# A change to a kernel

A Trainium2 kernel in Tile. Each change is traced through the code before it is run; then its result is given, and at the end why.

## The inputs

From the reference program:

~~~python
D_MODEL = 1024
BATCH = 1
SEQ = 1024
DEPTH = 2
N_A = DEPTH // 2
N_B = DEPTH - N_A
N_META = 16
A_EXPAND = 128
A_HEADS = D_MODEL // A_EXPAND
A_DV = D_MODEL // A_HEADS
A_CHUNK = 64
B_HEADS = 16
B_HDIM = D_MODEL // B_HEADS
Q_BLOCK = 128
FG_BIAS_INIT = 2.0
D_FF = ((8 * D_MODEL // 3 + 63) // 64) * 64
CONV_W = 3
EPS = 1e-6
kernel_name = "yoco_hgrn2_fox_hybrid"
_drawn_inputs = setup_inputs
def setup_inputs(seed: int = 0) -> dict:
    key = jax.random.key(seed)
    ks = jax.random.split(key, 16)
    D = D_MODEL
    def nrm(k, shape, scale):
        return jax.random.normal(k, shape, jnp.float32) * scale
    return {
        "x": nrm(ks[0], (BATCH, SEQ, D), 1.0),
        "meta_tokens": nrm(ks[1], (N_META, D), 1.0),
        "norm_gains": 1.0 + nrm(ks[2], (DEPTH, 4, D), 0.05),
        "a_w_in": nrm(ks[3], (N_A, D, 4 * D), D ** -0.5),
        "a_lb_logits": nrm(ks[4], (N_A + 1, D), 0.1),
        "a_head_norm": 1.0 + nrm(ks[5], (N_A, D), 0.05),
        "a_w_out": nrm(ks[6], (N_A, D, D), D ** -0.5),
        "kv_norm": 1.0 + nrm(ks[7], (D,), 0.05),
        "kv_w": nrm(ks[8], (D, 2 * D + B_HEADS), D ** -0.5),
        "fg_b": FG_BIAS_INIT + nrm(ks[9], (B_HEADS,), 0.1),
        "b_w_q": nrm(ks[10], (N_B, D, D), D ** -0.5),
        "b_w_out": nrm(ks[11], (N_B, D, D), D ** -0.5),
        "ffn_w_up": nrm(ks[12], (DEPTH, D, 2 * D_FF), D ** -0.5),
        "ffn_conv": nrm(ks[13], (DEPTH, CONV_W, 2 * D_FF), CONV_W ** -0.5),
        "ffn_w_down": nrm(ks[14], (DEPTH, D_FF, D), D_FF ** -0.5),
    }
def setup_inputs(seed=0):
    import zlib
    import numpy as np
    out = dict(_drawn_inputs(seed))
    spreads = {}
    factors = {}
    for name, (base, spread) in spreads.items():
        noise = np.random.default_rng([zlib.crc32(name.encode()), seed]).standard_normal(out[name].shape)
        drawn = base * np.exp(spread * noise) if base else spread * noise
        out[name] = __import__('jax').numpy.asarray(drawn.astype(out[name].dtype))
    for name, factor in factors.items():
        out[name] = (out[name] * factor).astype(out[name].dtype)
    return out
~~~

## The kernel

This version passes the check below. Lines that stand in the diff are not repeated here, as marked.

~~~python
from contextlib import ExitStack
import concourse.bass as bass
import concourse.tile as tile
from concourse import mybir
from concourse.masks import make_identity
from concourse._compat import with_exitstack
F32 = mybir.dt.float32
F32R = mybir.dt.float32r
BF16 = mybir.dt.bfloat16
I8 = mybir.dt.int8
U32 = mybir.dt.uint32
AF = mybir.ActivationFunctionType
ALU = mybir.AluOpType
AX = mybir.AxisListType
PSUM = bass.MemoryType.PSUM
P = 128
D = 1024
KT = D // P
NMETA = 16
SEQ = 1024
T = NMETA + SEQ
HEADS = 8
CH = 64
NPAIR = SEQ // (2 * CH)
DFF = 2752
FT = (DFF + P - 1) // P
EPS = 1e-6
BLK_A = [(0, 348), (348, 346), (694, 346)]
BLK_B = [(14, 342), (356, 342), (698, 342)]
# ... lines 30 to 38 stand in the diff
    nc = tc.nc
    A, V, G, PE = nc.scalar, nc.vector, nc.gpsimd, nc.tensor
    cst = ctx.enter_context(tc.tile_pool(name="cst", bufs=1))
    ar = ctx.enter_context(tc.tile_pool(name="ar", bufs=1))
    sm = ctx.enter_context(tc.tile_pool(name="sm", bufs=1))
    ps = ctx.enter_context(tc.tile_pool(name="ps", bufs=1, space=PSUM))
    cnt = [0]
    def nm(s):
        cnt[0] += 1
        return f"{s}_{cnt[0]}"
    def unit(i, name, dt=F32):
# ... lines 50 to 57 stand in the diff
    make_identity(nc, ident)
    ones = cst.tile([P, P], F32, name="ones")
    V.memset(ones, 1.0 / D)
    eps = cst.tile([P, 1], F32, name="eps")
    V.memset(eps, EPS)
    gsb = cst.tile([P, 9, KT], F32, name="gsb")
    nc.sync.dma_start(gsb, gains)
    hg = cst.tile([P, KT], F32, name="hg")
    nc.sync.dma_start(hg, head_g)
    lb2 = cst.tile([P, 2, KT], F32, name="lb2")
    nc.sync.dma_start(lb2, lbl)
    cw = cst.tile([P, 2, 2 * FT - 1, 3], F32, name="cw")
    nc.sync.dma_start(cw, convw)
    lmx = cst.tile([P, KT], F32, name="lmx")
    V.tensor_max(lmx, lb2[:, 0], lb2[:, 1])
    for j in range(2):
        V.tensor_sub(lb2[:, j], lb2[:, j], lmx)
    A.activation(lb2, lb2, AF.Exp)
    V.tensor_add(lmx, lb2[:, 0], lb2[:, 1])
    V.reciprocal(lmx, lmx)
    V.tensor_mul(lmx, lb2[:, 0], lmx)
    fa = cst.tile([P, KT], F32, name="fa")
    V.tensor_scalar(fa, lmx, -0.5, 0.5, ALU.mult, ALU.add)
    nfa = cst.tile([P, KT], F32, name="nfa")
    V.tensor_scalar(nfa, fa, -1.0, None, ALU.mult)
    fb = cst.tile([P, KT], F32, name="fb")
    V.tensor_add(fb, fa, lmx)
    def split(hi, lo, src):
        A.copy(hi, src)
        V.tensor_sub(lo, src, f(hi))
    class Weights:
        def __init__(self, raws, slots):
            self.raws, self.slots, self.r, self.s = raws, slots, 0, 0
        def load(self, parts, name):
            raw = unit(self.raws[self.r % len(self.raws)], "raw")
            self.r += 1
            a, b = self.slots[self.s % len(self.slots)]
# ... lines 95 to 102 stand in the diff
            r3 = lambda raw: raw[:, :D].rearrange("p (k c) -> p k c", c=P)
            raw, wh, wl = self.load(
                lambda raw: [(r3(raw)[:, :, i * n:(i + 1) * n], w[:, c0:c0 + n].rearrange("(k p) c -> p k c", p=P))
                             for i, c0 in enumerate(c0s)], name)
            if gain is not None:
                G.tensor_mul(r3(raw), r3(raw), gain.unsqueeze(2).to_broadcast([P, KT, P]))
            with tc.high_priority(offset=OFF):
                split(wh[:, :D], wl[:, :D], raw[:, :D])
            return lambda kt: (wh[:, kt * P:(kt + 1) * P], wl[:, kt * P:(kt + 1) * P])
        def rows(self, w, r0, n=P, name="w"):
            raw, wh, wl = self.load(lambda raw: [(raw[:n, :D], w[r0:r0 + n, :])], name)
            with tc.high_priority(offset=OFF):
                split(wh[:n, :D], wl[:n, :D], raw[:n, :D])
            return lambda ot: (wh[:n, ot * P:(ot + 1) * P], wl[:n, ot * P:(ot + 1) * P])
    def mm3(pt, pairs, sl):
        n = len(pairs)
        for j, ((wh, wl), (xh, xl)) in enumerate(pairs):
            PE.matmul(pt, wh, xh[:, sl], start=(j == 0), stop=False)
            PE.matmul(pt, wh, xl[:, sl], start=False, stop=False)
            PE.matmul(pt, wl, xh[:, sl], start=False, stop=(j == n - 1))
    def proj(w, x, blocks, tag="pj"):
        for t0, n in blocks:
            pt = psum(tag)[:, :n]
            sl = slice(t0, t0 + n)
            mm3(pt, [(w(kt), x[kt]) for kt in range(KT)], sl)
# ... lines 128 to 145 stand in the diff
    def post(acc, m, sl, gpost, res, keep, pre=None):
        n = sl.stop - sl.start
        r1 = rstd_of(acc)
# ... lines 149 to 155 stand in the diff
            dst = keep(kt, sl)
            nc.sync.dma_start(dst, mk[:, n - dst.shape[-1]:])
            if pre is not None:
                split_gain(pre[1][kt], mk, pre[0], kt, sl)
                acc = sumsq(acc, mk)
        if pre is not None:
            rstd_of(acc, pre[2][:, sl])
    def split_gain(x, src, g, kt, sl):
        xh, xl = x[0][:, sl], x[1][:, sl]
        if g is None:
            return split(xh, xl, src)
        g = gsb[:, g, kt:kt + 1]
        A.mul(xh, src, g)
        V.scalar_tensor_tensor(xl, src, g, f(xh), ALU.mult, ALU.subtract)
    def dump(us, sl=slice(0, T)):
        dv = dbg.rearrange("(k p) t -> p k t", p=P)
        for kt in range(KT):
# ... lines 173 to 192 stand in the diff
    V.memset(smask[:, NMETA:T].rearrange("p (c t) -> p c t", t=CH)[:, :, 0:1], 0.0)
    cmask = cst.tile([P, 4, P], I8, name="cmask")
    G.memset(cmask, 1)
    G.affine_select(cmask, cmask, pattern=[[0, 4], [1, P]], compare_op=ALU.is_ge, fill=0, base=0, channel_multiplier=-1)
    V.memset(cmask[0:CH, :, CH:P], 0)
    at = unit(44, "at")
    G.memset(at, 0.0)
    ssb = cst.tile([P, NPAIR + 1], F32, name="ssb")
    V.memset(ssb, 1.0)
    o_u = [None] * HEADS
    t3 = lambda u: u[:, :D].rearrange("p (j v) -> p j v", v=P)
    pr = lambda j: slice(NMETA + j * P, NMETA + (j + 1) * P)
    def head(h):
        s_u = unit(33, "s")
        lf = unit(34, "lf")
        b_u = unit(35, "b")
# ... lines 209 to 224 stand in the diff
        V.tensor_scalar(s_u, s_u, nfa[:, hs], fa[:, hs], ALU.mult, ALU.add)
        V.tensor_tensor_scan(b_u, smask, lf, 0.0, ALU.mult, ALU.add)
        V.tensor_sub(d_u[:, :NMETA], b_u[:, NMETA - 1:NMETA].to_broadcast([P, NMETA]), b_u[:, :NMETA])
        dv = d_u[:, NMETA:].rearrange("p (c t) -> p c t", t=CH)
        bv = b_u[:, NMETA:].rearrange("p (c t) -> p c t", t=CH)
        V.tensor_sub(dv, bv[:, :, CH - 1:CH].to_broadcast([P, 2 * NPAIR, CH]), bv)
        eb = lf
        A.activation(eb, b_u, AF.Exp)
        A.activation(b_u, b_u, AF.Exp, scale=-1.0)
        A.activation(d_u, d_u, AF.Exp)
        for pt, sl in proj(W.cols(w_in, [2 * D + h * P]), hn, BLK_A):
            V.tensor_mul(vT[:, sl], pt, r0[:, sl])
        V.tensor_mul(b_u, b_u, s_u)
        V.tensor_mul(d_u, d_u, s_u)
        ki, ko = b_u, d_u
# ... lines 240 to 246 stand in the diff
            PE.transpose(pm[:NMETA, :P], src[:, :NMETA], ident)
            A.copy(mt[:, j], pm[:NMETA, :P])
            for b4 in range(2):
                pt = psum("g")
                for j4 in range(4):
                    PE.transpose(pt[:, j4 * P:(j4 + 1) * P], src[:, pr(4 * b4 + j4)], ident)
                A.copy(dst[:, 4 * b4:4 * b4 + 4].rearrange("p j v -> p (j v)"), pt)
        decay = sm.tile([P, 2 * NPAIR + 1], F32, tag="decay", name=nm("decay"))
        V.tensor_copy(decay[:, 0:1], eb[:, NMETA - 1:NMETA])
        V.tensor_copy(decay[:, 1:], eb[:, NMETA:].rearrange("p (c t) -> p c t", t=CH)[:, :, CH - 1])
        pm = psum("g")
        PE.matmul(pm[:NMETA, :NMETA], ki[:, :NMETA], qi[:, :NMETA], start=True, stop=True)
        V.memset(am, 0.0)
        V.copy_predicated(am, cmask[:NMETA, 0, :NMETA], pm[:NMETA, :NMETA])
        for b4 in range(2):
            pt = psum("g")
            for j4 in range(4):
                s = pr(4 * b4 + j4)
                PE.matmul(pt[:, j4 * P:(j4 + 1) * P], ki[:, s], qi[:, s], start=True, stop=True)
            V.copy_predicated(at[:, 512 * b4:512 * b4 + 512], cmask.rearrange("p j c -> p (j c)"), pt)
        atv = t3(at)
        pm = psum("g")
        PE.matmul(pm[:, :P], mt[:, 1], mt[:, 0], start=True, stop=True)
# ... lines 270 to 276 stand in the diff
            if q4 == 0:
                pd = [psum("pd") for _ in range(2)]
                po = psum("po")
            oc = slice(q4 * P, (q4 + 1) * P)
            for c in range(2):
                if 2 * j + c < 15:
                    cs = slice(c * CH, (c + 1) * CH)
                    PE.matmul(pd[c][:, oc], kt_[cs, j], vt[cs, j], start=True, stop=True)
            PE.matmul(po[:, oc], atv[:, j], vt[:, j], start=True, stop=False)
            for c in range(2):
                n = 2 * j + c
                tk = slice(NMETA + n * CH, NMETA + (n + 1) * CH)
                PE.matmul(po[c * CH:(c + 1) * CH, oc], qi[:, tk], S[:, n % 8], start=False, stop=True)
                if n < 15:
                    V.scalar_tensor_tensor(S[:, (n + 1) % 8], S[:, n % 8], decay[:, n + 1:n + 2], pd[c][:, oc],
                                           ALU.mult, ALU.add)
# ... lines 293 to 299 stand in the diff
        A.activation(sq[:NMETA, 0], om, AF.Square)
        V.tensor_reduce(ss[:NMETA, NPAIR:], sq[:NMETA, 0], AX.X, ALU.add)
        A.activation(ss, ss, AF.Sqrt, scale=1.0 / P, bias=eps)
        V.reciprocal(ss, ss)
        V.tensor_mul(on, on, ss[:, :NPAIR].unsqueeze(2).to_broadcast([P, NPAIR, P]))
        V.tensor_scalar(om, om, ss[:NMETA, NPAIR:], None, ALU.mult)
        o_u[h] = unit(16 + h, f"o{h}")
        def out(pt, sl):
            V.scalar_tensor_tensor(o_u[h][:, sl], pt, hg[:, hs], sg[:, sl], ALU.mult, ALU.mult)
        pm = psum("g")
        PE.transpose(pm[:, :NMETA], om, ident[:NMETA, :NMETA])
        out(pm[:, :NMETA], slice(0, NMETA))
        for b4 in range(2):
            pt = psum("g")
            for j4 in range(4):
                PE.transpose(pt[:, j4 * P:(j4 + 1) * P], on[:, 4 * b4 + j4], ident)
            out(pt, slice(NMETA + 512 * b4, NMETA + 512 * b4 + 512))
    V.tensor_scalar(hg, hg, 0.5, None, ALU.mult)
    for h in range(HEADS):
        head(h)
    if stage == 1:
        return dump(o_u)
    def mixer_out(o, w, blocks, WW, oh, ol, mix, done):
        ou = [None] * KT
        def part(kts):
            ws = {}
            for kt in kts:
                ou[kt] = (unit(oh[kt], f"oh{kt}", F32R), unit(ol[kt], f"ol{kt}", F32R))
                a, b = blocks[0][0], blocks[-1][0] + blocks[-1][1]
                split(ou[kt][0][:, a:b], ou[kt][1][:, a:b], o(kt)[:, a:b])
                ws[kt] = WW.rows(w, kt * P)
            return ws
        ws = part(range(4))
        mx = [None] * KT
        for ot in range(KT):
            mx[ot] = unit(mix[ot], f"mix{ot}")
            for t0, n in blocks:
                pt, sl = psum("pj")[:, :n], slice(t0, t0 + n)
                mm3(pt, [(ws[kt](ot), ou[kt]) for kt in range(4)], sl)
                A.copy(mx[ot][:, sl], pt)
        ws = part(range(4, 8))
        for t0, n in blocks:
            sl = slice(t0, t0 + n)
            acc = None
            for ot in range(KT):
                pt = psum("pj")[:, :n]
                mm3(pt, [(ws[kt](ot), ou[kt]) for kt in range(4, 8)], sl)
                with tc.high_priority(offset=OFF):
                    V.tensor_add(mx[ot][:, sl], mx[ot][:, sl], pt)
# ... lines 349 to 356 stand in the diff
            XU[kt] = (unit(XS[2 * kt], f"xh{kt}", F32R), unit(XS[2 * kt + 1], f"xl{kt}", F32R))
        return XU[kt]
# ... lines 359 to 372 stand in the diff
    def ffn(l, blocks, x, r, WW, hid, accu, done):
# ... lines 374 to 381 stand in the diff
            else:
                G.tensor_copy(u[:, :2], last)
            A.activation(y, u[:, 2:], AF.Copy, scale=cw[:, l, j, 2:3])
            V.scalar_tensor_tensor(y, u[:, 1:n + 1], cw[:, l, j, 1:2], y, ALU.mult, ALU.add)
            V.scalar_tensor_tensor(y, u[:, :n], cw[:, l, j, 0:1], y, ALU.mult, ALU.add)
            nh = sm.tile([P, 2], F32, tag="halo", name=nm("halo"), bufs=12)
            G.tensor_copy(nh, u[:, n:])
            return y, nh
        def tile_up(j):
            c0, m = HID[j]
            hh, hl = (unit(i, f"h{j}", F32R) for i in hid[count["hid"] % len(hid)])
            count["hid"] += 1
            ws = [WW.cols(w_up[l], [c0]), WW.cols(w_up[l], [DFF + c0])] if m == P else [WW.cols(w_up[l], [c0, DFF + c0])]
            halo = [None, None]
            def block(t0, n):
                sl, y = slice(t0, t0 + n), []
                for i, w in enumerate(ws):
                    pt = psum("pj")[:, :n]
                    mm3(pt, [(w(kt), x[kt]) for kt in range(KT)], sl)
                    with tc.high_priority(offset=OFF):
# ... lines 402 to 408 stand in the diff
                V.tensor_mul(yv, yv, yg)
                split(hh[:m, sl], hl[:m, sl], yv)
            return (hh[:m], hl[:m]), block
        count = {"hid": 0}
        for ci, ch in enumerate(CHUNKS):
            if ci == 0:
                ups = [tile_up(j) for j in ch]
                for t0, n in blocks:
                    for _, block in ups:
                        block(t0, n)
                hs = [h_ for h_, _ in ups]
            else:
                hs = []
                for j in ch:
                    h_, block = tile_up(j)
                    for t0, n in blocks:
                        block(t0, n)
                    hs.append(h_)
            ws = [WW.rows(w_dn[l], *HID[j]) for j in ch]
            last = ci == len(CHUNKS) - 1
            for t0, n in blocks if last else [(None, None)]:
                acc = None
                for ot in range(KT):
                    if ci == 0:
                        acc_u[ot] = unit(accu[ot], f"acc{ot}")
                    for b0, bn in ([(t0, n)] if last else blocks):
                        sl = slice(b0, b0 + bn)
                        pt = psum("g")[:, :bn]
                        mm3(pt, [(w(ot), h_) for w, h_ in zip(ws, hs)], sl)
                        with tc.high_priority(offset=OFF):
                            if ci == 0:
                                A.copy(acc_u[ot][:, sl], pt)
                            else:
                                V.tensor_add(acc_u[ot][:, sl], acc_u[ot][:, sl], pt)
                            if last:
                                acc = sumsq(acc, acc_u[ot][:, sl])
                if last:
# ... lines 446 to 460 stand in the diff
    y = x2 = [xunits(kt) for kt in range(KT)]
    QT, NQ = 114, 9
    identb = cst.tile([P, QT], BF16, name="identb")
# ... lines 464 to 481 stand in the diff
                PE.matmul(pt[:64], wf[:, kt], y[kt][j][:, sl], start=(kt + j == 0), stop=(kt + j == KT))
# ... lines 483 to 499 stand in the diff
        return slots[(count[key] - 1) % len(slots)]
    def pieces(w):
# ... lines 502 to 525 stand in the diff
                for j in range(2):
# ... lines 527 to 551 stand in the diff
            for i in range(3):
                q0 = g0 + i * QT
                kn = q0 + QT
                L = unit(rot("p", PU), "L")
                c4 = sm.tile([P, 8], F32, tag="c4", name=nm("c4"), bufs=4)[:QT]
                pad = min(T, -(-kn // P) * P)
                if pad > kn:
                    G.memset(L[:QT, kn:pad], 0.0)
                pcs = pieces(kn)
                for x, (a, b) in enumerate(pcs):
                    pt = psum("pd")[:QT, :b - a]
                    lastp = x == len(pcs) - 1
                    PE.matmul(pt, q[0][:, q0:q0 + QT], k[:, a:b], start=True, stop=False)
# ... lines 565 to 582 stand in the diff
                for i in range(f0, 3):
                    PE.transpose(pt[:kw, i * QT:(i + 1) * QT], pu[i][0][:QT, kt * P:kt * P + kw], ident[:QT, :QT])
                ps_ = ts = slice(f0 * QT, gn)
                A.copy(th[:kw, ts], pt[:kw, ps_])
                V.tensor_sub(tl[:kw, ts], pt[:kw, ps_], f(th[:kw, ts]))
                vk = v[:, kt] if kw == P else tail
# ... lines 589 to 595 stand in the diff
    for hp in range(KT):
        heads(hp)
# ... lines 598 to 625 stand in the diff
    import numpy as np
    a = {k: np.asarray(v) for k, v in inputs.items()}
    feat = lambda x: np.ascontiguousarray(x.reshape(-1, KT, P).transpose(2, 0, 1))
    w = {}
    w["hT"] = np.ascontiguousarray(np.concatenate([a["meta_tokens"], a["x"][0]], 0).T)
    w["gains"] = feat(np.concatenate([a["norm_gains"].reshape(8, D), a["kv_norm"][None]], 0))
    w["lbl"] = feat(a["a_lb_logits"])
    w["w_in"] = a["a_w_in"][0]
    w["head_g"] = feat(a["a_head_norm"])[:, 0]
    w["w_oa"] = a["a_w_out"][0]
    w["kv_w"] = a["kv_w"]
    w["fg_b"] = a["fg_b"].reshape(BH, 1)
    w["w_q"] = a["b_w_q"][0]
    w["w_ob"] = a["b_w_out"][0]
    w["w_up"] = a["ffn_w_up"]
    cw, nf = a["ffn_conv"], (FT - 1) * P
    full = lambda c: c[..., :nf].reshape(2, 3, FT - 1, P)
    half = np.concatenate([cw[..., nf:DFF], cw[..., DFF + nf:]], -1)[:, :, None]
    cw = np.concatenate([full(cw[..., :DFF]), half, full(cw[..., DFF:])], 2)
    w["convw"] = np.ascontiguousarray(cw.transpose(3, 0, 2, 1))
    w["w_dn"] = a["ffn_w_down"]
    return {f"in_{k}_dram": np.ascontiguousarray(v) for k, v in w.items()}
def kernel(**inputs):
    import numpy as np
    import concourse.bacc as _bacc
    from concourse.bass_utils import run_bass_kernel_spmd as _run
    nc = _bacc.Bacc("TRN2", target_bir_lowering=False, num_devices=1)
    arrays = layout(inputs)
    args = [nc.dram_tensor(n, a.shape, mybir.dt.from_np(a.dtype), kind="ExternalInput").ap() for n, a in arrays.items()]
    args.append(nc.dram_tensor("out_0_dram", [D, SEQ], F32, kind="ExternalOutput").ap())
    with tile.TileContext(nc) as tc:
        tile_yoco(tc, *args)
    r = _run(nc, [arrays], core_ids=[0])
    return np.ascontiguousarray(r.results[0]["out_0_dram"].T)[None]
~~~

## The check

Each version is built for the chip and then run in the instruction-level simulator with its race detector on. The run must end, and the outputs must be finite and agree with the reference within bounds. A version can fail by a data race, a semaphore race, a deadlock, NaN or inf, wrong values, a read of memory that it has not written, or a refusal by the build. The simulator fills memory that was never written with NaN and refuses most reads of bytes that still belong to an earlier tile. Tile gives a tile its slot at its first write; tiles of one tag take their slots in the order in which the code first writes them, while other ready work may be reordered; a deadlock over slots is found when the kernel is built.

## Change 1, to the kernel above

~~~diff
--- before.py
+++ after.py
@@ -30,9 +30,11 @@
 BH = 16
 HD = 64
 HID = [(j * P, P) for j in range(DFF // P)] + [(DFF // P * P, DFF % P)]
-CHUNKS = [[0, 1, 2], [3, 4, FT - 1], *[[j, j + 1, j + 2] for j in range(5, 17, 3)], [17, 18, 19, 20]]
+CHUNKS = [[0, 1, FT - 1], [2, 3, 4], *[[j, j + 1, j + 2] for j in range(5, 17, 3)], [17, 18, 19, 20]]
 OFF = 1000
-PSB = {"pj": 3, "g": 2, "pd": 2, "po": 1}
+QR = 116
+SMB = {"u": 2, "y": 3, "sq": 2, "acc": 2, "rstd": 1, "res": 2}
+PSB = {"pj": 2, "g": 3, "pd": 2, "po": 1}
 @with_exitstack
 def tile_yoco(ctx: ExitStack, tc: tile.TileContext, hT, gains, lbl, w_in, head_g, w_oa,
               kv_w, fg_b, w_q, w_ob, w_up, convw, w_dn, out, dbg=None, stage=99):
@@ -50,8 +52,8 @@
         return ar.tile([P, T], dt, tag=f"u{i}", name=nm(name))
     def psum(tag):
         return ps.tile([P, 512], F32, tag=tag, name=nm(tag), bufs=PSB[tag])
-    def tmp(n, name="t"):
-        return sm.tile([P, 350], F32, tag="t", name=nm(name), bufs=6)[:, :n]
+    def tmp(tag, n, dt=F32):
+        return sm.tile([P, 350], dt, tag=tag, name=nm(tag), bufs=SMB[tag])[:, :n]
     def f(ap):
         return ap.bitcast(F32)
     ident = cst.tile([P, P], F32, name="ident")
@@ -95,8 +97,9 @@
             self.s += 1
             wh = unit(a, name + "h", F32R)
             wl = unit(b, name + "l", F32R)
-            for dst, src in parts(raw):
-                nc.sync.dma_start(dst, src)
+            with tc.high_priority(offset=OFF):
+                for dst, src in parts(raw):
+                    nc.sync.dma_start(dst, src)
             return raw, wh, wl
         def cols(self, w, c0s, gain=None, name="w"):
             n = P // len(c0s)
@@ -128,18 +131,30 @@
             yield pt, sl
     def rstd_of(acc, r=None):
         n = acc.shape[-1]
-        pt = psum("g")[:, :n]
-        PE.matmul(pt, ones, acc, start=True, stop=True)
-        r = tmp(n, "rstd") if r is None else r
-        A.activation(r, pt, AF.Sqrt, bias=eps)
-        V.reciprocal(r, r)
-        return r
+        cs = [slice(c, min(c + QR, n)) for c in range(0, n, QR)]
+        pt = psum("g")
+        for j, c in enumerate(cs):
+            PE.matmul(pt[:c.stop - c.start, j:j + 1], acc[:, c], ones[:, :1], start=True, stop=True)
+        q = sm.tile([P, 4], F32, tag="rq", name=nm("rq"), bufs=2)
+        m = cs[-1].stop - cs[-1].start
+        for rows, j in ((m, slice(0, len(cs))),) if m == QR else ((QR, slice(0, 2)), (m, slice(2, 3))):
+            A.activation(q[:rows, j], pt[:rows, j], AF.Sqrt, bias=eps[:rows])
+            V.reciprocal(q[:rows, j], q[:rows, j])
+        dg = tmp("rstd", n)
+        pr = psum("g")[:, :n]
+        for j, c in enumerate(cs):
+            m = c.stop - c.start
+            V.tensor_scalar(dg[:m, c], ident[:m, :m], q[:m, j:j + 1], float(D), ALU.mult, ALU.mult)
+            PE.matmul(pr[:, c], ones[:m], dg[:m, c], start=True, stop=True)
+        if r is None:
+            return pr
+        A.copy(r, pr)
     def sumsq(acc, src):
         if acc is None:
-            acc = tmp(src.shape[-1], "acc")
+            acc = tmp("acc", src.shape[-1])
             A.activation(acc, src, AF.Square)
         else:
-            sq = tmp(src.shape[-1], "sq")
+            sq = tmp("sq", src.shape[-1])
             A.activation(sq, src, AF.Square)
             G.tensor_add(acc, acc, sq)
         return acc
@@ -149,7 +164,7 @@
         acc = None
         for kt in range(KT):
             mk = m[kt][:, sl]
-            rs = sm.tile([P, 348], F32, tag="res", name=nm("res"), bufs=3)[:, :n]
+            rs = tmp("res", n)
             nc.sync.dma_start(rs, res[kt][:, sl])
             V.scalar_tensor_tensor(mk, mk, gsb[:, gpost, kt:kt + 1], r1, ALU.mult, ALU.mult)
             V.tensor_add(mk, mk, rs)
@@ -173,20 +188,22 @@
             nc.sync.dma_start(dv[:, kt, sl], us[kt][:, sl])
     h_dram = [nc.dram_tensor(f"h{j}", [KT, P, T], F32, kind="Internal").ap() for j in range(3)]
     o_dram = nc.dram_tensor("ob", [KT, P, T], F32, kind="Internal").ap()
-    c_dram = nc.dram_tensor("cneg", [BH, T], F32, kind="Internal").ap()
+    c_dram = nc.dram_tensor("csum", [BH, T], F32, kind="Internal").ap()
     hn = [(unit(kt, f"hnh{kt}", F32R), unit(8 + kt, f"hnl{kt}", F32R)) for kt in range(KT)]
     x0 = [unit(16 + kt, f"x{kt}") for kt in range(KT)]
-    r0 = unit(47, "r0")
+    r0 = unit(45, "r0")
     hTv = hT.rearrange("(k p) t -> k p t", p=P)
+    W = Weights([30, 31], [(24, 25), (26, 27), (28, 29)])
+    w0 = W.cols(w_in, [D])
     for t0, n in BLK_A:
         sl = slice(t0, t0 + n)
-        acc = None
         for kt in range(KT):
             nc.sync.dma_start(x0[kt][:, sl], hTv[kt][:, sl])
             split_gain(hn[kt], x0[kt][:, sl], 0, kt, sl)
+        acc = None
+        for kt in range(KT):
             acc = sumsq(acc, x0[kt][:, sl])
         rstd_of(acc, r0[:, sl])
-    W = Weights([30, 31], [(24, 25), (26, 27), (28, 29)])
     smask = unit(32, "smask", BF16)
     V.memset(smask, 1.0)
     V.memset(smask[:, 0:1], 0.0)
@@ -209,16 +226,16 @@
         d_u = unit(36, "d")
         vT = unit(37, "vT")
         sg = unit(38 + h % 2, "sg")
-        qi = unit(40 + h % 2, "qi")
-        vt, kt_, S = (t3(unit(i, n)) for i, n in ((42, "vt"), (43, "kt"), (46, "S")))
+        qi = unit(40, "qi")
+        vt, kt_, S = (t3(unit(i, n)) for i, n in ((42, "vt"), (43, "kt"), (41, "S")))
         on = kt_
         hs = slice(h, h + 1)
-        for pt, sl in proj(W.cols(w_in, [D + h * P]), hn, BLK_A):
+        for pt, sl in proj(W.cols(w_in, [D + h * P]) if h else w0, hn, BLK_A):
             V.tensor_mul(s_u[:, sl], pt, r0[:, sl])
             A.activation(s_u[:, sl], s_u[:, sl], AF.Tanh, scale=0.5)
         for pt, sl in proj(W.cols(w_in, [3 * D + h * P]), hn, BLK_A):
             V.tensor_mul(sg[:, sl], pt, r0[:, sl])
-            th = tmp(sl.stop - sl.start, "th")
+            th = tmp("y", sl.stop - sl.start)
             A.activation(th, sg[:, sl], AF.Tanh, scale=0.5)
             V.scalar_tensor_tensor(sg[:, sl], th, 1.0, sg[:, sl], ALU.add, ALU.mult)
         A.activation(lf, s_u, AF.Ln, scale=fa[:, hs], bias=fb[:, hs])
@@ -240,7 +257,7 @@
         for pt, sl in proj(W.cols(w_in, [h * P]), hn, BLK_A):
             V.tensor_mul(qi[:, sl], pt, eb[:, sl])
             G.tensor_mul(qi[:, sl], qi[:, sl], r0[:, sl])
-        mt = tmp(2 * P, "mt")[:NMETA].rearrange("p (j v) -> p j v", v=P)
+        mt = tmp("u", 2 * P)[:NMETA].rearrange("p (j v) -> p j v", v=P)
         am = sm.tile([NMETA, NMETA], F32, tag="am", name=nm("am"))
         for src, dst, j in ((vT, vt, 0), (ko, kt_, 1)):
             pm = psum("g")
@@ -270,7 +287,7 @@
         V.tensor_copy(S[:, 0], pm[:, :P])
         pm = psum("g")
         PE.matmul(pm[:NMETA, :P], am, mt[:, 0], start=True, stop=True)
-        om = tmp(P, "om")[:NMETA]
+        om = tmp("u", P)[:NMETA]
         A.copy(om, pm[:NMETA, :P])
         for j in range(NPAIR):
             q4 = j % 4
@@ -293,7 +310,7 @@
             if q4 == 3:
                 A.copy(on[:, j - 3:j + 1].rearrange("p j v -> p (j v)"), po)
         ss = sm.tile([P, NPAIR + 1], F32, tag="ss", name=nm("ss"))
-        sq = t3(unit(46, "sq"))
+        sq = t3(unit(41, "sq"))
         A.activation(sq, on, AF.Square)
         V.memset(ss, 1.0)
         V.tensor_reduce(ss[:, :NPAIR], sq, AX.X, ALU.add)
@@ -349,8 +366,8 @@
                     acc = sumsq(acc, mx[ot][:, sl])
             done(acc, mx, sl)
         return mx
-    W = Weights([30, 31], [(24, 25), (26, 27), (28, 29), (38, 40), (37, 44), (42, 43), (46, 47), (39, 41)])
-    XS = [0, 1, 2, 3, 8, 9, 10, 11, 20, 21, 22, 23, 38, 40, 24, 25]
+    W = Weights([30, 31], [(24, 25), (26, 27), (28, 29), (38, 32), (37, 41), (42, 43), (39, 44), (24, 25)])
+    XS = [0, 1, 2, 3, 8, 9, 10, 11, 20, 21, 22, 23, 26, 27, 28, 29]
     XU = {}
     def xunits(kt):
         if kt not in XU:
@@ -359,14 +376,14 @@
     class Lazy:
         def __getitem__(self, kt):
             return xunits(kt)
-    r1 = unit(32, "r1")
+    r1 = unit(40, "r1")
     keep = lambda j: lambda kt, sl: h_dram[j][kt][:, sl]
     mx = mixer_out(lambda kt: o_u[kt], w_oa, BLK_A, W, [0, 1, 2, 3, 16, 17, 18, 19], [8, 9, 10, 11, 33, 34, 35, 36],
                    [4, 5, 6, 7, 12, 13, 14, 15],
                    lambda acc, m, sl: post(acc, m, sl, 1, hTv, keep(0), (2, Lazy(), r1)))
     if stage == 2:
         for kt in range(KT):
-            t = unit(26, "dbg")
+            t = unit(30, "dbg")
             nc.sync.dma_start(t, h_dram[0][kt])
             nc.sync.dma_start(dbg.rearrange("(k p) t -> k p t", p=P)[kt], t)
         return
@@ -374,8 +391,8 @@
         acc_u = [None] * KT
         def conv(pt, j, last, sl):
             n = pt.shape[-1]
-            u = tmp(n + 2, "u")
-            y = tmp(n, "y")
+            u = tmp("u", n + 2)
+            y = tmp("y", n)
             V.tensor_mul(u[:, 2:], pt, r[:, sl])
             if last is None:
                 G.memset(u[:, :2], 0.0)
@@ -402,7 +419,7 @@
                         yi, halo[i] = conv(pt, j + i * FT, halo[i], sl)
                     y.append(yi)
                 if m < P:
-                    y.append(tmp(n, "yv"))
+                    y.append(tmp("y", n))
                     A.copy(y[1][:m], y[0][m:2 * m])
                 yg, yv = y[0][:m], y[1][:m]
                 A.activation(yg, yg, AF.Silu)
@@ -446,15 +463,15 @@
                     done(acc, acc_u, slice(t0, t0 + n))
     HIDS = [(16, 33), (17, 34), (18, 35), (19, 36)]
     ACCS = [4, 5, 6, 7, 12, 13, 14, 15]
-    W = Weights([30, 31], [(26, 27), (28, 29), (37, 44), (42, 43), (46, 47), (39, 41)])
+    W = Weights([30, 31, 45], [(38, 32), (37, 41), (42, 43), (39, 44), (24, 25)])
     x1 = [xunits(kt) for kt in range(KT)]
     XU = {}
-    r2 = unit(32, "r2")
+    r2 = unit(40, "r2")
     ffn(0, BLK_A, x1, r1, W, HIDS, ACCS,
         lambda acc, m, sl: post(acc, m, sl, 3, h_dram[0], keep(1), (None, Lazy(), r2)))
     if stage == 3:
         for kt in range(KT):
-            t = unit(26, "dbg")
+            t = unit(30, "dbg")
             nc.sync.dma_start(t, h_dram[1][kt])
             nc.sync.dma_start(dbg.rearrange("(k p) t -> k p t", p=P)[kt], t)
         return
@@ -464,18 +481,19 @@
     V.tensor_copy(identb, ident[:, :QT])
     maskb = cst.tile([P, QT], BF16, name="maskb")
     G.memset(maskb, 0.0)
-    G.affine_select(maskb, maskb, pattern=[[-1, QT]], compare_op=ALU.is_ge, fill=-1e30, base=0, channel_multiplier=1)
+    G.affine_select(maskb, maskb, pattern=[[-1, QT]], compare_op=ALU.is_ge, fill=1e30, base=0, channel_multiplier=1)
     fgb = cst.tile([BH, 1], F32, name="fgb")
     nc.sync.dma_start(fgb, fg_b)
-    wf = unit(13, "wfg", F32R)[:, :KT * 64].rearrange("p (k c) -> p k c", c=64)
+    wf = unit(45, "wfg", F32R)[:, :KT * 64].rearrange("p (k c) -> p k c", c=64)
     V.memset(wf.bitcast(U32), 0)
-    wr = tmp(KT * BH, "wr").rearrange("p (k c) -> p k c", c=BH)
+    wr = tmp("u", KT * BH).rearrange("p (k c) -> p k c", c=BH)
     nc.sync.dma_start(wr, kv_w[:, 2 * D:].rearrange("(k p) c -> p k c", p=P))
     V.tensor_mul(wr, wr, gsb[:, 8].unsqueeze(2).to_broadcast([P, KT, BH]))
     A.copy(wf[:, :, :BH], wr)
     V.tensor_sub(wf[:, :, 32:32 + BH], wr, f(wf[:, :, :BH]))
-    z, za, zc = unit(6, "z")[:BH], unit(7, "za")[:BH], unit(12, "zc")[:BH]
-    for t0, n in BLK_A:
+    z, za, zc = unit(38, "z")[:BH], unit(32, "za")[:BH], unit(19, "zc")[:BH]
+    def zf(i):
+        t0, n = BLK_A[i]
         pt, sl = psum("pj")[:, :n], slice(t0, t0 + n)
         for kt in range(KT):
             for j in range(2):
@@ -483,17 +501,19 @@
         A.copy(za[:, sl], pt[32:32 + BH])
         V.tensor_add(z[:, sl], za[:, sl], pt[:BH])
         V.tensor_mul(z[:, sl], z[:, sl], r2[:BH, sl])
-    A.activation(za, z, AF.Abs, bias=fgb)
-    A.activation(za, za, AF.Exp, scale=-1.0)
-    A.activation(za, za, AF.Ln, bias=1.0)
-    V.tensor_scalar(z, z, fgb, 0.0, ALU.add, ALU.min)
-    V.tensor_sub(za, za, z)
-    V.memset(z, 1.0)
-    V.tensor_tensor_scan(zc, z, za, 0.0, ALU.mult, ALU.add)
-    nc.sync.dma_start(c_dram, zc)
-    W = Weights([30, 31], [(26, 27), (28, 29), (37, 44)])
-    KS, QS, VS = [42, 43, 46], [(39, 41), (18, 16)], [19, 33, 34, 35]
-    PU, PTS = [6, 7, 12, 13, 14], [15, 47, 17]
+    def forget():
+        A.activation(za, z, AF.Abs, bias=fgb)
+        A.activation(za, za, AF.Exp, scale=-1.0)
+        A.activation(za, za, AF.Ln, bias=1.0)
+        V.tensor_scalar(z, z, fgb, 0.0, ALU.add, ALU.min)
+        V.tensor_sub(za, z, za)
+        V.memset(z, 1.0)
+        V.tensor_tensor_scan(zc, z, za, 0.0, ALU.mult, ALU.add)
+        nc.sync.dma_start(c_dram, zc)
+    W = Weights([30, 31], [(37, 41), (42, 43), (39, 44), (14, 15)])
+    KS, QS, VS = [24, 25, 6], [(33, 34), (35, 36)], [17, 18, 4, 5]
+    PU = [13, 14, 15, 19, 38]
+    pTh, pTl = unit(32, "pTh", F32R), unit(45, "pTl", F32R)
     count = {"p": 0, "pt": 0}
     def rot(key, slots):
         count[key] += 1
@@ -502,24 +522,32 @@
         k = -(-w // 512)
         b = [2 * round(w * j / k / 2) for j in range(k)] + [w]
         return list(zip(b[:-1], b[1:]))
-    def heads(hp):
-        ks = [unit(KS[(2 * hp + j) % 3], f"ks{j}", F32R) for j in range(2)]
-        lo, hi = slice(0, HD), slice(HD, P)
-        for pt, sl in proj(W.cols(kv_w, [hp * P], gsb[:, 8]), y, BLK_A):
-            k32 = tmp(sl.stop - sl.start, "k32")
-            V.tensor_mul(k32, pt, r2[:, sl])
-            for j, (a, b) in enumerate(((lo, hi), (hi, lo))):
-                A.copy(ks[j][a, sl], k32[a])
-                V.tensor_sub(ks[j][b, sl], k32[a], f(ks[j][a, sl]))
-        vT = unit(36, "vT")
-        for pt, sl in proj(W.cols(kv_w, [D + hp * P], gsb[:, 8]), y, BLK_A):
-            V.tensor_mul(vT[:, sl], pt, r2[:, sl])
+    lo, hi = slice(0, HD), slice(HD, P)
+    def load_w(which, hp):
+        return W.cols(*{"k": (kv_w, [hp * P], gsb[:, 8]), "v": (kv_w, [D + hp * P], gsb[:, 8]),
+                        "q": (w_q, [hp * P], gsb[:, 4])}[which])
+    def k_part(hp):
+        w, ks = load_w("k", hp), [unit(KS[(2 * hp + j) % 3], f"ks{j}", F32R) for j in range(2)]
+        def block(i):
+            for pt, sl in proj(w, y, BLK_A[i:i + 1]):
+                k32 = tmp("y", sl.stop - sl.start)
+                with tc.high_priority(offset=OFF):
+                    V.tensor_mul(k32, pt, r2[:, sl])
+                for j, (a, b) in enumerate(((lo, hi), (hi, lo))):
+                    A.copy(ks[j][a, sl], k32[a])
+                    V.tensor_sub(ks[j][b, sl], k32[a], f(ks[j][a, sl]))
+        return ks, block
+    def v_part(hp, vu=16):
+        w, vT = load_w("v", hp), unit(vu, "vT")
         vs = [unit(VS[(2 * hp + j) % 4], f"vs{j}", F32R)[:, :D].rearrange("p (k c) -> p k c", c=P) for j in range(2)]
-        tail = sm.tile([P, 350], F32R, tag="t", name=nm("tail"), bufs=6)[:NMETA, :2 * P].rearrange(
-            "p (k c) -> p k c", c=P)
-        for k4 in range(3):
-            pt = psum("g")
-            if k4 < 2:
+        tail = tmp("res", 2 * P, F32R)[:NMETA].rearrange("p (k c) -> p k c", c=P)
+        def block(i):
+            for pt, sl in proj(w, y, BLK_A[i:i + 1]):
+                with tc.high_priority(offset=OFF):
+                    V.tensor_mul(vT[:, sl], pt, r2[:, sl])
+        def turn():
+            for k4 in range(2):
+                pt = psum("g")
                 for k in range(4):
                     PE.transpose(pt[:, k * P:(k + 1) * P], vT[:, (4 * k4 + k) * P:(4 * k4 + k + 1) * P], ident)
                 p3 = pt.rearrange("p (k c) -> p k c", c=P)
@@ -527,25 +555,53 @@
                     d = vs[j][:, 4 * k4:4 * k4 + 4]
                     A.copy(d[:, :, :HD], p3[:, :, j * HD:(j + 1) * HD])
                     V.tensor_sub(d[:, :, HD:], p3[:, :, j * HD:(j + 1) * HD], f(d[:, :, :HD]))
-            else:
-                PE.transpose(pt[:NMETA, :P], vT[:, SEQ:], ident)
-                for j in range(2):
-                    A.copy(tail[:, j, :HD], pt[:NMETA, j * HD:(j + 1) * HD])
-                    V.tensor_sub(tail[:, j, HD:], pt[:NMETA, j * HD:(j + 1) * HD], f(tail[:, j, :HD]))
-        qs = [[unit(QS[j][i], f"q{j}{i}", F32R) for i in range(2)] for j in range(2)]
-        for pt, sl in proj(W.cols(w_q, [hp * P], gsb[:, 4]), y, BLK_B):
-            q32 = tmp(sl.stop - sl.start, "q32")
-            V.scalar_tensor_tensor(q32, pt, HD ** -0.5, r2[:, sl], ALU.mult, ALU.mult)
-            for j, (a, b) in enumerate(((lo, hi), (hi, lo))):
-                q1, q2 = qs[j]
-                A.copy(q1[a, sl], q32[a])
-                A.copy(q2[b, sl], q32[a])
-                V.tensor_sub(q2[a, sl], q32[a], f(q1[a, sl]))
-                V.tensor_sub(q1[b, sl], q32[a], f(q1[a, sl]))
+            pt = psum("g")[:NMETA, :P]
+            PE.transpose(pt, vT[:, SEQ:], ident)
+            p3 = pt.rearrange("p (k c) -> p k c", c=HD)
+            A.copy(tail[:, :, :HD], p3)
+            V.tensor_sub(tail[:, :, HD:], p3, f(tail[:, :, :HD]))
+        return (vs, tail), block, turn
+    def q_part(hp):
+        w, qs = load_w("q", hp), [[unit(QS[j][i], f"q{j}{i}", F32R) for i in range(2)] for j in range(2)]
+        def block(i):
+            for pt, sl in proj(w, y, BLK_B[i:i + 1]):
+                q32 = tmp("y", sl.stop - sl.start)
+                with tc.high_priority(offset=OFF):
+                    V.scalar_tensor_tensor(q32, pt, -HD ** -0.5, r2[:, sl], ALU.mult, ALU.mult)
+                for j, (a, b) in enumerate(((lo, hi), (hi, lo))):
+                    q1, q2 = qs[j]
+                    A.copy(q1[a, sl], q32[a])
+                    A.copy(q2[b, sl], q32[a])
+                    V.tensor_sub(q2[a, sl], q32[a], f(q1[a, sl]))
+                    A.copy(q1[b, sl], f(q2[a, sl]))
+        return qs, block
+    parts = {}
+    def heads(hp):
+        if hp == 0:
+            k, v, q, v1 = k_part(0), v_part(0), q_part(0), v_part(1, 38)
+            parts[1] = v1
+            for i in range(3):
+                zf(i)
+                for x in (k, v, q, v1):
+                    x[1](i)
+            forget()
+            v[2]()
+            v1[2]()
+        else:
+            k = k_part(hp)
+            v = parts[hp] if hp in parts else v_part(hp)
+            q = q_part(hp)
+            for x in (k, v, q):
+                if x is not parts.get(hp):
+                    for i in range(3):
+                        x[1](i)
+                if x is v and hp not in parts:
+                    v[2]()
+        W.slots = W.slots[:3]
         for j in range(2):
-            cn = unit(4 + j, "cn")
+            cn = unit([7, 12][j], "cn")
             nc.sync.dma_start(cn, c_dram[2 * hp + j:2 * hp + j + 1, :].to_broadcast([P, T]))
-            attend(qs[j], ks[j], vs[j], tail[:, j], cn, o_dram[hp], j)
+            attend(q[0][j], k[0][j], v[0][0][j], v[0][1][:, j], cn, o_dram[hp], j)
     def attend(q, k, v, tail, cn, o, j):
         for g0, gn in BLK_B:
             pu = []
@@ -565,18 +621,18 @@
                     PE.matmul(pt, q[1][:, q0:q0 + QT], k[:, a:b], start=False, stop=not lastp)
                     if lastp:
                         PE.matmul(pt[:, b - a - QT:], identb[:QT], maskb[:QT], start=False, stop=True)
-                    V.tensor_tensor_reduce(L[:QT, a:b], pt, cn[:QT, a:b], 1.0, -3e38 if x == 0 else c4[:, x - 1:x],
-                                           ALU.add, ALU.max, c4[:, x:x + 1])
-                V.tensor_scalar(c4[:, 4:5], c4[:, len(pcs) - 1:len(pcs)], -1.0, None, ALU.mult)
-                A.activation(L[:QT, :kn], L[:QT, :kn], AF.Exp, bias=c4[:, 4:5], accum_out=c4[:, 5:6])
+                    V.tensor_tensor_reduce(L[:QT, a:b], pt, cn[:QT, a:b], 1.0, 3e38 if x == 0 else c4[:, x - 1:x],
+                                           ALU.add, ALU.min, c4[:, x:x + 1])
+                A.activation(L[:QT, :kn], L[:QT, :kn], AF.Exp, scale=-1.0, bias=c4[:, len(pcs) - 1:len(pcs)],
+                             accum_out=c4[:, 5:6])
                 V.reciprocal(c4[:, 6:7], c4[:, 5:6])
-                V.tensor_scalar(L[:QT, :kn], L[:QT, :kn], c4[:, 6:7], None, ALU.mult)
+                G.tensor_scalar(L[:QT, :kn], L[:QT, :kn], c4[:, 6:7], None, ALU.mult)
                 pu.append((L, kn))
             nk = -(-pu[-1][1] // P)
             av = psum("po")
             for kt in range(nk):
-                pT = unit(rot("pt", PTS), "pT", F32R)
-                th, tl = pT[:, :gn], pT[:, gn:2 * gn]
+                c0 = rot("pt", [0, gn, 2 * gn])
+                th, tl = pTh[:, c0:c0 + gn], pTl[:, c0:c0 + gn]
                 kw = min(P, T - kt * P)
                 f0 = min(i for i in range(3) if kt * P < pu[i][1])
                 pt = psum("g")
@@ -589,7 +645,7 @@
                 PE.matmul(av[:, ps_], vk, th[:kw, ts], start=(kt == 0), stop=False)
                 PE.matmul(av[:, ps_], vk, tl[:kw, ts], start=False, stop=(kt == nk - 1))
             r, r2 = slice(j * HD, (j + 1) * HD), slice((1 - j) * HD, (2 - j) * HD)
-            ot = tmp(gn, "o")
+            ot = tmp("sq", gn)
             A.copy(ot[r], av[r, :gn])
             V.tensor_add(ot[r], ot[r], av[r2, :gn])
             nc.sync.dma_start(o[r, g0:g0 + gn], ot[r])
@@ -598,28 +654,28 @@
     B0 = BLK_B[0][0]
     def dump_dram(src):
         for kt in range(KT):
-            t = unit(26, "dbg")
+            t = unit(30, "dbg")
             nc.sync.dma_start(t[:, B0:], src[kt][:, B0:])
             nc.sync.dma_start(dbg.rearrange("(k p) t -> k p t", p=P)[kt][:, B0:], t[:, B0:])
     if stage == 4:
         return dump_dram(o_dram)
     def oload(kt):
-        t = unit([36, 43][kt % 2], "oin")
+        t = unit([16, 18][kt % 2], "oin")
         nc.sync.dma_start(t[:, B0:], o_dram[kt][:, B0:])
         return t
-    W = Weights([30, 31], [(26, 27), (28, 29), (37, 44), (19, 33), (39, 41), (18, 16), (26, 27), (28, 29)])
-    XS = [0, 1, 2, 3, 8, 9, 10, 11, 36, 43, 46, 47, 42, 32, 19, 33]
+    W = Weights([30, 31], [(37, 41), (42, 43), (39, 44), (25, 17), (33, 34), (35, 36), (24, 45), (19, 38)])
+    XS = [0, 1, 2, 3, 8, 9, 10, 11, 16, 18, 17, 25, 37, 41, 42, 43]
     XU = {}
-    r3 = unit(17, "r3")
+    r3 = unit(32, "r3")
     mixer_out(oload, w_ob, BLK_B, W, [0, 1, 2, 3, 4, 5, 6, 7], [8, 9, 10, 11, 12, 13, 14, 15],
-              [20, 21, 22, 23, 38, 40, 24, 25],
+              [20, 21, 22, 23, 26, 27, 28, 29],
               lambda acc, m, sl: post(acc, m, sl, 5, h_dram[1], keep(2), (6, Lazy(), r3)))
     if stage == 5:
         return dump_dram(h_dram[2])
-    W = Weights([30, 31], [(37, 44), (34, 35), (39, 41), (18, 16), (26, 27), (28, 29)])
+    W = Weights([30, 31, 40], [(39, 44), (33, 34), (35, 36), (24, 45), (19, 38)])
     x3 = [xunits(kt) for kt in range(KT)]
     outv = out.rearrange("(k p) t -> k p t", p=P)
-    ffn(1, BLK_B, x3, r3, W, [(4, 12), (5, 13), (6, 14), (7, 15)], [20, 21, 22, 23, 38, 40, 24, 25],
+    ffn(1, BLK_B, x3, r3, W, [(4, 12), (5, 13), (6, 14), (7, 15)], [20, 21, 22, 23, 26, 27, 28, 29],
         lambda acc, m, sl: post(acc, m, sl, 7, h_dram[2],
                                 lambda kt, sl: outv[kt][:, max(sl.start - NMETA, 0):sl.stop - NMETA]))
 def layout(inputs):
~~~

### Trace

1. The hunks in order.
   - CHUNKS: the first chunk becomes [0, 1, 21].
   - PSB: pj 3→2, g 2→3. Tag "t" is split into u/y/sq/acc/rstd/res.
   - Weight DMAs run at high priority.
   - rstd_of: a column matmul, a [P,4] "rq" tile, a diagonal and a broadcast matmul in "g". It may return PSUM.
   - post: "res" goes through tmp.
   - Mixer A: r0 on unit 45, early w0, qi on 40, S and sq on 41.
   - New Weights slots and XS; r1 and r2 on 40; the ffn raws gain 45.
   - Forget gate: sign flipped; z/za/zc on 38/32/19; wfg on 45; zf(i) and forget() become functions.
   - heads: split into k/v/q parts. Pair 0 also computes pair 1's V, with vT on unit 38.
   - attend: min instead of max, exp scale -1, scaling on G, pTh/pTl on 32/45 in three column ranges.
   - Final mixer and ffn: new unit numbers.

2. Space. Units 46 and 47 go and 45 comes, leaving 46 tags of 1040*4 = 4160 B, which is 191360.
   - cst, padded to 32 B: ident 512, ones 512, eps 32, gsb 288, hg 32, lb2 64, cw 1056, lmx 32, three f tiles 96, cmask 512, ssb 64, identb 256, maskb 256, fgb 32. Sum 3744.
   - sm: 12*1408 = 16896, rq 64, am 64, decay 96, ss 64, halo 384, c4 128. Sum 17696.
   - Total 212800, against 224-16 = about 208 KiB in the Trainium skill's SBUF page. It fits, narrowly.
   - PSUM: 2+3+2+1 = 8 banks.

3. rstd_of. For n=348, cs has three slices of 116; for 346 the last has 114; for 342 it has 110. `PE.matmul(pt[:c.stop - c.start, j:j + 1], acc[:, c], ones[:, :1], ...)` gives the mean per token. Three start=True groups share one bank, but each is a single matmul. By the Trainium skill's PSUM page start clears bits and not data, so columns 0 and 1 survive column 2. Unequal m takes rows 116 for columns 0:2 and m for column 2, so no unwritten row is read. The diagonal is scaled by 1024 and `ones` holds 1/1024, so pr holds the rstd on all 128 partitions. In post, r1 is the one PSUM input of the scalar_tensor_tensor. During post r1 holds one g bank until its last read, and the closing rstd_of, which reads the finished acc, takes at most two after that, so 3 banks are enough. Clean.

4. First ffn chunk. Can five live weights fit? Tiles 0 and 1 load two each and tile 21 one, so 5, and both ffn slot lists have 5 entries. The row weights come after the blocks and reuse slots whose readers come earlier in the code. The hidden slots number 4, and the last chunk has 4 tiles. Closed.

5. Sign flip. q is scaled by -1/8, the mask fill is +1e30, and csum holds z's running minimum-form sum, the negative of the earlier one. So L is the negated logit, min replaces max, and exp(-L + min) is the same softmax numerator. `A.copy(q1[b, sl], f(q2[a, sl]))` copies the low half written one line before. Values hold.

6. Units around the forget gate. wfg (45) is written by the memset at once and read through zf(2). pTl (45) is first written in attend, after forget. za (32) ends in forget and pTh (32) starts in attend. zc (19) is read by the c_dram store, and PU's 19 comes later. cn uses 7 and 12, free by then. That leaves unit 38: `z, za, zc = unit(38, "z")[:BH], ...` and `v_part(1, 38)`, where `vT = unit(vu, "vT")`. The ar pool has bufs=1, so one tag has one slot. Are the two lifetimes disjoint?

7. heads(0) by hand. The loop is `for i in range(3): zf(i)`, then `for x in (k, v, q, v1): x[1](i)`, and forget() follows the loop.
   - i=0: zf(0) does `V.tensor_add(z[:, sl], za[:, sl], pt[:BH])`, the first write of z, so z takes tag u38. k, v and q block 0 run through pj, writing 24/25, 16 and 33–36. v1 block 0 fills a pj bank and then does `V.tensor_mul(vT[:, sl], pt, r2[:, sl])` on the vT of tag u38. This is that tile's first write, and it needs z released.
   - z's later accessors are zf(1), zf(2), then Abs, tensor_scalar, tensor_sub, `V.memset(z, 1.0)` and the scan in forget(). So z is freed only after the scan.
   Could the scheduler simply run this multiply later? It could, since zf(1) does not read vT. But its pj bank stays held until the multiply reads it.

8. Counting pj, with PSB["pj"] = 2.
   - v1 block 0 holds bank A.
   - i=1: zf(1) uses bank B and frees it; k, v and q block 1 use B in turn and free it.
   - v1 block 1 takes B. Its multiply writes the same vT and cannot start without the slot, so B is held too.
   - i=2: zf(2) calls `psum("pj")` and finds neither bank free. Tiles of one tag are first written in code order, so zf(2) cannot take its bank before the two v1 blocks take theirs.
   - forget's `A.activation(za, z, AF.Abs, bias=fgb)` reads all of z and needs zf(2)'s columns 694 to 1039.
   The cycle: vT(38) waits for z's release; the release waits for forget; forget waits for zf(2); zf(2) waits for a pj bank; both banks wait for vT(38).

9. Could the slot order be reversed, vT first? Code order puts zf(0)'s write of z before v1 block 0. If vT did go first, zf(0) would hold its own pj bank until v1[2](), which comes after all blocks and after forget, leaving z just as blocked. High priority on the multiply supplies no slot. No ordering frees 38.

10. Remaining places. W has four slots, (37,41), (42,43), (39,44), (14,15), for the four loads of pair 0; none is 38. The two live tails fill "res" at 2 bufs. G.tensor_scalar acts on SBUF only, so the PSUM ban on GpSimd is not touched. The final mixer's XS units are dead tiles when first written.

11. Forecast: the arithmetic and the tight SBUF sum hold up, but unit 38 serves two tiles whose lifetimes interleave, and two pj banks cannot hold the waiting results. This cycle exists on every schedule and precedes any numeric comparison. The slot allocation should find a deadlock when the kernel is built.

Verdict before the run: it deadlocks (chance of passing: 4 in 100).

### Result

The version deadlocked.

~~~text
DeadlockException: Deadlock detected!
Tile raw_3293_21409 (needed by I-21412, InstDMACopy from kernel.py::102) is waiting for a slot of tag 'u40' of pool 'ar' (bufs=1); all of that tag's slots are held by r2_785_5657.
Tile raw_2148_14939 (needed by I-14942, InstDMACopy from kernel.py::102) is waiting for a slot of tag 'u30' of pool 'ar' (bufs=1); all of that tag's slots are held by raw_2008_14175.
Tile wh_2009_14176 (needed by I-14180, InstTensorCopy from kernel.py::88) is waiting for a slot of tag 'u42' of pool 'ar' (bufs=1); all of that tag's slots are held by wh_1845_13131.
Tile L_1896_13641 (needed by I-13643, InstMemset from kernel.py::615) is waiting for a slot of tag 'u14' of pool 'ar' (bufs=1); all of that tag's slots are held by wh_1859_13153.
Tile L_1899_13652 (needed by I-13654, InstMemset from kernel.py::615) is waiting for a slot of tag 'u15' of pool 'ar' (bufs=1); all of that tag's slots are held by wl_1860_13154.
Tile raw_2153_14948 (needed by I-14951, InstDMACopy from kernel.py::102) is waiting for a slot of tag 'u31' of pool 'ar' (bufs=1); all of that tag's slots are held by raw_2013_14184.
Tile vT_1861_13159 (needed by I-13300, InstTensorTensor from kernel.py::547) is waiting for a slot of tag 'u38' of pool 'ar' (bufs=1); all of that tag's slots are held by z_1834_13116.
Tile wh_2014_14185 (needed by I-14189, InstTensorCopy from kernel.py::88) is waiting for a slot of tag 'u39' of pool 'ar' (bufs=1); all of that tag's slots are held by wh_1852_13142.
Tile pd_1901_13655 (needed by I-13656, InstMatmult from kernel.py::620) is waiting for a slot of tag 'pd' of pool 'ps' (bufs=2); all of that tag's slots are held by pd_1895_13633, pd_1898_13644.
Tile pj_1879_13439 (needed by I-13440, InstMatmult from kernel.py::500) is waiting for a slot of tag 'pj' of pool 'ps' (bufs=2); all of that tag's slots are held by pj_1871_13275, pj_1878_13413.
[cut]
~~~

## Trying a fix

Steps 6 to 8 found this fault. The message gives the same knot: vT_1861 waits for 'u38' under z_1834, and pj_1879 waits behind pj_1871 and pj_1878. `z` needs a unit that is idle until `forget()` ends. Unit 7 is next the first `cn`, filled from `c_dram` afterwards.

~~~diff
--- before.py
+++ after.py
@@ -492,5 +492,5 @@
     A.copy(wf[:, :, :BH], wr)
     V.tensor_sub(wf[:, :, 32:32 + BH], wr, f(wf[:, :, :BH]))
-    z, za, zc = unit(38, "z")[:BH], unit(32, "za")[:BH], unit(19, "zc")[:BH]
+    z, za, zc = unit(7, "z")[:BH], unit(32, "za")[:BH], unit(19, "zc")[:BH]
     def zf(i):
         t0, n = BLK_A[i]
~~~

Unit 7 comes free when the first ffn's `post` ends, which takes no pj bank, and its next tile is `cn`. The v1 multiply then gets u38 at once, both pj banks drain, and `forget()` runs. No tag or byte is added, so the SBUF total stays. The weight, L and pd waits in the printed part hang behind this knot. The message is cut, and a race or wrong value later in the run remains the risk. Chance of passing: 85 in 100.

The patched version passed the check.

The pass confirms that moving `z` to unit 7 frees u38 for pair 1's vT, and that no further deadlock, race or wrong value was hidden; the patched version was not run on a chip. The patch cures the fault and keeps the early V of pair 1. Its price is that `z` must wait for `post`'s last use of accumulator unit 7. Unit 12, the second `cn`, looks equally open, but no run tested it.

## Why change 1 failed

The deciding rule is in the code and the message: one slot for u38, two for pj, each kept until the last access. A tile that follows `z` in a one-slot tag cannot be written before the last use of `z` in `forget()`, so nothing that `forget()` waits for may need that write. Before the change `z` sat on unit 6, `vT` on unit 36, and the whole forget-gate computation stood ahead of `heads(0)`, so no pj result of a head stood between `z` and its release.

On a chip. The build stops while the instructions are being ordered, so no program exists and nothing reaches a chip.

The trace in hindsight. The forecast was right, and steps 7 and 8 decided it.

Step 9 reaches the right end by a short route: `v1[2]()` does not itself depend on `forget()`. With vT first, `zf(0)` and `zf(1)` would hold both banks and starve v1 block 1.

Recounting step 2 gives 212800 B, just under the page's figure of about 208 KiB. The failing run did not test the sign change of step 5. The patched version adds no tag and passes, which bears out that the tiles fit and that the values stay within bounds, though not the exact sum.

To carry over. When a change writes a tile earlier, check whether every slot of its tag is still held by tiles that are freed only later, and count how many slots of other tags, here the PSUM banks of pj, the waiting work keeps from the holder's own next step.
